# A change to a kernel

A Trainium2 kernel in raw Bass. Each change is traced through the code before it is run; then its result is given, and at the end why.

## The inputs

From the reference program:

~~~python
D_MODEL = 1024
BATCH = 1
SEQ = 512
DEPTH = 2
DEC_BATCH = 1
DEC_SEQ = 512
PAST_LEN = 128
GRID_W = 64
EPS = 1e-6
MLA_HEADS = 8
QK_NOPE = 64
QK_ROPE = 32
V_DIM = 64
Q_LORA = 256
KV_LORA = 256
ROPE_THETA = 10000.0
ATTN_BLOCK = 128
MLA_WIDTH = MLA_HEADS * V_DIM
NA_HEADS = 8
NA_DIM = 64
NA_WIN_H = 8
NA_WIN_W = 16
NA_WIDTH = NA_HEADS * NA_DIM
MIX0_WIDTH = MLA_WIDTH + NA_WIDTH
IN0_SIZES = (Q_LORA, KV_LORA, QK_ROPE, NA_WIDTH, NA_WIDTH, NA_WIDTH, MIX0_WIDTH)
IN0_WIDTH = sum(IN0_SIZES)
ML_HEADS = 4
ML_INNER = 2 * D_MODEL
ML_DIM = ML_INNER // ML_HEADS
ML_CONV = 5
QKV_BLOCK = 4
QKV_NB = ML_INNER // QKV_BLOCK
ML_CHUNK = 128
N_EVEN = (DEPTH + 1) // 2
N_ODD = DEPTH // 2
kernel_name = 'hybrid_mla_natten_mlstm_encoder'
~~~

The reference program's inputs, by name, type and shape:

~~~text
x_prompt: float32 [1, 512, 1024]
x_sample: float32 [1, 512, 1024]
c_prompt: float32 [1, 1024]
c_sample: float32 [1, 1024]
g_norm: float32 [2, 1024]
w_ada: float32 [2, 1024, 3072]
b_ada: float32 [2, 3072]
g_final: float32 [1024]
w_in0: float32 [1, 1024, 3104]
g_qlat: float32 [1, 256]
g_kvlat: float32 [1, 256]
w_uq: float32 [1, 256, 768]
w_ukv: float32 [1, 256, 1024]
na_rpb: float32 [1, 8, 15, 31]
w_out0: float32 [1, 1024, 1024]
w_in1: float32 [1, 1024, 4096]
conv_w: float32 [1, 5, 2048]
conv_b: float32 [1, 2048]
w_q: float32 [1, 512, 4, 4]
w_k: float32 [1, 512, 4, 4]
w_v: float32 [1, 512, 4, 4]
w_gate: float32 [1, 6144, 16]
b_gate: float32 [1, 16]
g_mh: float32 [1, 2048]
skip: float32 [1, 2048]
w_out1: float32 [1, 2048, 1024]
~~~

## The kernel

This version passes the check below. Parts that the changes do not touch are left out, as marked.

~~~python
import concourse.bass as bass
from concourse import mybir
F32 = mybir.dt.float32
F32R = mybir.dt.float32r
ALU = mybir.AluOpType
ACT = mybir.ActivationFunctionType
AX = mybir.AxisListType
P = 128
D = 1024
T = 512
G = 2
DC = D // P
TM = T // P
EPS = 1e-6
# ... lines 15 to 36 left out
for _n, _w in (("ident", P), ("perm", P), ("ones", P), ("cos", T), ("sin", T), ("dmf", P), ("dmb", P),
               ("sel", 8 * P), ("band", GRID_W), ("blk", 32), ("mf", 1), ("mb", 1), ("eps", 1), ("one", 1), ("mhalf", 1)):
# ... lines 39 to 47 left out
def trunk(nc, xs, vec_srcs, w_ada, w_in0, w_uq, w_ukv, rpb, w_out0, w_in1, w_q, w_k, w_v, w_gate, b_gate,
          w_out1, const_in, out):
    rpb_pad = nc.dram_tensor("rpb_pad", (HEADS * RPB_R, PADW), F32, kind="Internal").ap()
    sems = {}
    def sem(name):
        if name not in sems:
            sems[name] = nc.alloc_semaphore(name)
        return sems[name]
    free = [0]
    nc.alloc_sbuf_tensor("arena", [P, 53200], F32)
    arena_at = nc.sbuf_base - 4 * 53200
    def take(n, at=None):
        lo = free[0] if at is None else at
        if at is None:
            free[0] += (n + 7) // 8 * 8
        assert lo + n <= 53200, (lo, n)
        return nc.alloc_sbuf_tensor_at(f"at_{lo}_{n}", [P, n], F32, offset=arena_at + 4 * lo)[:, :]
    def chunks(ap, w):
        return ap.rearrange("p (c w) -> p c w", w=w)
    def take_r(name, n, at=None):
        lo = free[0] if at is None else at
        if at is None:
            free[0] += n
        assert lo + n <= 53200, (name, lo, n)
        return nc.alloc_sbuf_tensor_at(name, [P, n], F32R, offset=arena_at + 4 * lo)[:, :]
    const = take(CONST_W)
    def cst(name, rows=P):
        a, b = CONST[name]
        return const[0:rows, a:b]
    ident = cst("ident")
# ... lines 78 to 83 stand in the diff
    Gt = chunks(take(IC * P), P)
    BDv = chunks(take(IC * P), P)
    Weff = chunks(take(2 * IC * 40), 40)
    xT = chunks(take(DC * T), T)
    htmp = chunks(take(2 * T), T)
    rstd = take(T)
    warm = take(1)
    whi = take_r("w_hi", PAIRS * DC * P).rearrange("p (s k n) -> p s k n", s=PAIRS, k=DC)
    wlo = take_r("w_lo", PAIRS * DC * P).rearrange("p (s k n) -> p s k n", s=PAIRS, k=DC)
    wring = take(SLOTS * DC * P).rearrange("p (s k n) -> p s k n", s=SLOTS, k=DC)
    acc = take(T)
    LAYER = free[0]
    def at_layer():
        free[0] = LAYER
    at_layer()
    rowsA, rowsB = take(P), take(P)
    siluc = take(DC * G)
    padt = take(PADW)
    rpbt = take(32)
    Araw = take(3 * 64).rearrange("p (w c i) -> p w c i", w=3, i=4)
    X = take(3 * IC * P).rearrange("p (w c m) -> p w c m", w=3, m=P)
# ... lines 105 to 110 stand in the diff
    lat = chunks(take(4 * T), T)
    kr = take(T)
    Pt = chunks(take(3 * T, at=LAYER), T)
# ... lines 114 to 120 stand in the diff
    nak = chunks(take(4 * T), T)
    nav = chunks(take(4 * T), T)
    k_lo = free[0]
    kcat = chunks(take(8 * T), T)
    vmla = chunks(take(4 * T), T)
    nmx = take(64)
    rsum = take(64)
    rinv = take(64)
    q_lo = free[0]
    qcat = chunks(take(8 * T), T)
    otok = chunks(take(4 * D), D)
    sg0 = chunks(take(2 * T, at=LAYER), T)
    otmp = chunks(take(2 * T, at=LAYER + 2 * T), T)
    o_lo = q_lo + 8 * T
    xin = chunks(take(4 * D, at=o_lo), D)
# ... lines 136 to 141 stand in the diff
    qpe = chunks(take(2 * T, at=o_lo + 6 * T), T)
    def pair(name, hi_at, lo_at, n=DC):
        return (chunks(take_r(name + "_hi", n * T, at=hi_at), T), chunks(take_r(name + "_lo", n * T, at=lo_at), T))
    h_A = pair("h_a", k_lo, o_lo)
    h_D = pair("h_d", n_lo, n_lo + DC * T)
    o_D = pair("o_d", n_lo + 2 * DC * T, q_lo)
    assert n_lo + 3 * DC * T <= q_lo
    at_layer()
    xm = chunks(take(IC * T), T)
    xc = chunks(take(IC * T), T)
    L1 = free[0]
    sq1 = chunks(take(2 * T), T)
    lnv1 = take(T)
    utmp = chunks(take(2 * T), T)
    yconv = chunks(take(2 * T), T)
    sg1 = chunks(take(2 * T), T)
    h_E = pair("h_e", free[0], free[0] + DC * T)
    u_H = pair("u_h", LAYER, LAYER + IC * T, n=IC)
    assert free[0] + 2 * DC * T <= 53200
    free[0] = L1
    Vt = chunks(take(4 * T), T)
    kk = chunks(take(4 * T), T)
    Pd = take(2 * 1280)
    Dm = chunks(take(4 * T), T)
    Mm = chunks(take(2 * T), T)
    nf = take(T)
    hs = chunks(take(4 * T), T)
    denr = take(T)
    mrow = take(T)
    cols = take(64).rearrange("p (m k r) -> p m k r", m=4, k=2)
    den = take(8)
    bnst = take(4 * 6)
    mv = take(8).rearrange("p (m k) -> p m k", k=2)
    hrs = take(4)
    hln = take(4)
    free[0] = L1
    g_rows = [take(T, at=L1 + T * (8 + n)) for n in range(14)]
    yst = chunks(take(4 * D, at=LAYER), D)
    PS = [nc.alloc_psum_tensor(f"ps{n}", [P, T], F32) for n in range(8)]
    def ps(n):
        return PS[n][:, :]
    def va(name, n=0):
        return vecA[:, VA[name][0] + n:VA[name][0] + n + 1]
    def vb(name, n=0):
        return vecB[:, VB[name][0] + n:VB[name][0] + n + 1]
    ADA = 2 * DC
    with nc.Block() as block:
        @block.sync
        def _(sp):
            sp.dma_start(const, const_in[:, :]).then_inc(sem("p_const"), 16)
            for k, (tile, row, src) in enumerate(vec_srcs):
                t = rowsA if tile == 0 else rowsB
                n = src.shape[0]
                sp.wait_ge(sem("p_zero"), 2)
                sp.dma_start(t[row:row + n, :], src).then_inc(sem("p_rows"), 16)
            for b in range(ADA):
                l, k = divmod(b, DC)
# ... lines 199 to 208 stand in the diff
            for k, off in ((0, 0), (1, 4)):
                for d in range(2):
                    pool.dma_start(bif[4 * d:4 * d + 4, k:k + 1],
                                   b_gate[8 * d + off:8 * d + off + 4].rearrange("(n a) -> n a", a=1))\
                        .then_inc(sem("p_bg"), 16)
            pool.memset(padt[0:120, :], 0.0).then_inc(sem("p_pad0"), 1)
            pool.wait_ge(sem("p_pad0"), 1)
            lo = GRID_W - WIN_W
            pool.dma_start(rpbt[0:120, 0:RPB_C], rpb).then_inc(sem("p_rpb"), 16)
            pool.wait_ge(sem("p_rpb"), 16)
            pool.tensor_copy(padt[0:120, lo:lo + RPB_C], rpbt[0:120, 0:RPB_C][:, ::-1]).then_inc(sem("p_pad"), 1)
            pool.wait_ge(sem("p_pad"), 1)
# ... lines 221 to 226 stand in the diff
                dve.wait_ge(sem("p_ada_used"), DC * (l + 1))
                if l:
                    dve.wait_ge(sem("p_modT"), 1)
                for n in range(6):
                    dve.tensor_copy(modrow[0:G, n * T:(n + 1) * T], ps(2 + n)[32 * (n % 4):32 * (n % 4) + G]).then_inc(sem("p_modrow"), 1)
            def mod_columns(dve, l):
                dve.wait_ge(sem("p_modT"), l + 1)
                lo = VA["bada"][0] + 24 * l
                dve.tensor_tensor(mod[:, l], ps(l)[:, 0:48].rearrange("p (c g) -> p c g", g=G),
                                  vecA[:, lo:lo + 24].unsqueeze(2).to_broadcast([P, 24, G]), ALU.add)\
                    .then_inc(sem("p_mod"), 1)
            dve.memset(rowsA, 0.0).then_inc(sem("p_zero"), 1)
            dve.memset(rowsB, 0.0).then_inc(sem("p_zero"), 1)
            dve.wait_ge(sem("p_vecT"), 1)
            dve.tensor_copy(vecA, ps(0)[:, 0:P]).then_inc(sem("p_vec"), 1)
            dve.tensor_copy(vecB, ps(0)[:, P:2 * P]).then_inc(sem("p_vec"), 1)
            dve.wait_ge(sem("p_raw"), 48)
            blk = cst("blk").unsqueeze(2).to_broadcast([P, 32, 4])
            for w in range(3):
                for c in range(IC):
                    a = Araw[:, w, c, :].unsqueeze(1).to_broadcast([P, 32, 4])
                    dve.tensor_tensor(X[:, w, c, :].rearrange("p (n i) -> p n i", i=4), a, blk, ALU.mult)\
                        .then_inc(sem("p_X"), 1)
            dve.memset(Weff.rearrange("p c x -> p (c x)"), 0.0).then_inc(sem("p_weff0"), 1)
            mod_rows(dve, 0)
            mod_columns(dve, 0)
            dve.wait_ge(sem("p_weff0"), 1)
            for c in range(IC):
                dve.wait_ge(sem("p_fold"), c + 1)
                dve.tensor_copy(Gt[:, c], ps(c % 2)[:, 0:P]).then_inc(sem("p_folded"), 1)
                dve.tensor_copy(BDv[:, c], ps(c % 2)[:, P:2 * P]).then_inc(sem("p_folded"), 1)
                for k in range(2):
                    dve.tensor_copy(Weff[:, 2 * c:2 * c + 2, 32 * k:32 * k + 8].rearrange("p a (d j) -> p a d j", d=2),
                                    ps(c % 2)[:, 2 * P:2 * P + 32].rearrange("p (a d k j) -> p a d k j", a=2, d=2, k=2)
                                    [:, :, :, k, :]).then_inc(sem("p_folded"), 1)
            mod_rows(dve, 1)
            mod_columns(dve, 1)
            dve.wait_ge(sem("p_mod"), 2)
            lo = VA["gn"][0]
            for l in range(2):
                for g in range(G):
                    dve.scalar_tensor_tensor(scl[:, l, :, g], mod[:, l, DC:2 * DC, g], 1.0,
                                             vecA[:, lo + 8 * l:lo + 8 * l + 8], ALU.add, ALU.mult)\
                        .then_inc(sem("p_mod"), 1)
        @block.scalar
        def _(act):
# ... lines 273 to 278 stand in the diff
                pe.wait_ge(sem("p_silu"), 1)
                if l:
                    pe.wait_ge(sem("p_modrow"), 6)
                for k in range(DC):
                    b = DC * l + k
                    pe.wait_ge(sem(f"p_w{b % 4}"), 16 * (b // 4 + 1))
                    for n in range(6):
                        lo = 32 * (n % 4)
                        last = pe.matmul(ps(2 + n)[lo:lo + G], siluc[:, G * k:G * k + G], ada_w[:, b % 4, n * T:(n + 1) * T],
                                         start=(k == 0), stop=(k == DC - 1))
                    last.then_inc(sem("p_ada_used"), 1)
                    if between:
                        for c in range(IC // DC * k, IC // DC * (k + 1)):
                            between(c)
            def fold(c):
                if c == 0:
                    pe.wait_ge(sem("p_mod"), 1)
                    pe.wait_ge(sem("p_wg"), 16)
                    pe.wait_ge(sem("p_X"), 48)
                if c >= 2:
                    pe.wait_ge(sem("p_folded"), 4 * (c - 1))
                b = ps(c % 2)
                pe.matmul(b[:, 0:P], X[:, 1, c], X[:, 0, c], start=True, stop=True)
                pe.transpose(b[:, P:2 * P], X[:, 2, c], ident)
                pe.matmul(b[:, 2 * P:2 * P + 16], X[:, 0, c], wg[:, c], start=True, stop=False)
                pe.matmul(b[:, 2 * P:2 * P + 16], X[:, 1, c], wg[:, IC + c], start=False, stop=True)
                pe.matmul(b[:, 2 * P + 16:2 * P + 32], X[:, 2, c], wg[:, 2 * IC + c], start=True, stop=True)\
                    .then_inc(sem("p_fold"), 1)
            def ada_T(l):
                pe.wait_ge(sem("p_modrow"), 6 * (l + 1))
                for c in range(3 * DC):
                    at = G * c
                    last = pe.transpose(ps(l)[:, at:at + G], modrow[0:G, c * P:(c + 1) * P], ident[0:G, 0:G])
# ... lines 312 to 314 left out
            pe.transpose(ps(0)[:, 0:P], rowsA, ident)
            pe.transpose(ps(0)[:, P:2 * P], rowsB, ident).then_inc(sem("p_vecT"), 1)
# ... lines 317 to 321 left out
    prologue_sems = set(sems) | {"x_in"}
    def w_src(b):
# ... lines 324 to 338 left out
            return cut(w_in1, INNER + (b - B_Z) * P)
        j, half = divmod(b - B_OUT1, 2)
        return cut(w_out1[half * D:(half + 1) * D, :], j * P)
    streamed = [0]
    def stream_weights(sp, consumed_to):
        while streamed[0] < min(consumed_to + PAIRS + SLOTS, B_END):
            b = streamed[0]
            if b >= SLOTS:
                sp.wait_ge(sem("w_lo"), b - SLOTS + 1)
            sp.dma_start(wring[:, b % SLOTS], w_src(b)).then_inc(sem(f"w_in{b % SLOTS}"), 16)
            streamed[0] += 1
    def act_split(act, b):
        if b >= B_END:
            return
        act.wait_ge(sem(f"w_in{b % SLOTS}"), 16 * (b // SLOTS + 1))
        if b >= PAIRS:
            act.wait_ge(sem("blk_done"), b - PAIRS + 1)
        act.activation(whi[:, b % PAIRS], wring[:, b % SLOTS], ACT.Copy).then_inc(sem("w_hi"), 1)
    def dve_split(dve, b):
        if b >= B_END:
            return
        dve.wait_ge(sem("w_hi"), b + 1)
        dve.tensor_tensor(wlo[:, b % PAIRS], wring[:, b % SLOTS], whi[:, b % PAIRS].bitcast(F32), ALU.subtract)\
            .then_inc(sem("w_lo"), 1)
    def three(pe, o, stationary, moving, first, final):
        pe.matmul(o, stationary[0], moving[0], start=first, stop=False)
        pe.matmul(o, stationary[0], moving[1], start=False, stop=False)
# ... lines 366 to 372 stand in the diff
                pool.wait_ge(sem("sq_added"), DC * (n - 1) + c)
                pool.tensor_tensor(acc, acc, sqb[:, c % 2], ALU.add).then_inc(sem("sq_added"), 1)
    def pe_mean_square(pe, n, bank):
        pe.wait_ge(sem("sq_added"), DC * n)
# ... lines 377 to 389 stand in the diff
                    .then_inc(sem("h_scaled"), 1)
            if c >= 1:
                k = c - 1
# ... lines 393 to 400 stand in the diff
        pe.wait_ge(sem("w_lo"), b + 1)
        for k in range(DC):
            if h_use is not None:
                pe.wait_ge(sem("h_lo"), DC * h_use + k + 1)
            last = three(pe, out_ap, (whi[:, b % PAIRS, k], wlo[:, b % PAIRS, k]), (src[0][:, k], src[1][:, k]),
                         k == 0, k == DC - 1)
        last.then_inc(sem("blk_done"), 1)
    with nc.Fori(0, G) as g:
        with nc.Block() as block:
            @block.sync
            def _(sp):
                for k in range(2):
                    for dst, w, a, e in ((uq[:, k, 0:512], w_uq, 0, NOPE), (uq[:, k, 512:768], w_uq, NOPE, QK),
                                         (ukv[:, k, 0:512], w_ukv, 0, NOPE), (ukv[:, k, 512:1024], w_ukv, NOPE, NOPE + VD)):
                        src = w[k * P:(k + 1) * P, :].rearrange("p (h d) -> p h d", h=HEADS)[:, :, a:e]
                        sp.dma_start(dst.rearrange("p (h d) -> p h d", h=HEADS), src).then_inc(sem("up_in"), 16)
                stream_weights(sp, B_GATE)
            @block.tensor
# ... lines 419 to 435 stand in the diff
                    for m in range(TM):
                        last = pe.transpose(ps(7 if c % 2 else 4)[:, m * P:(m + 1) * P],
                                            navT[:, c % 2, m * P:(m + 1) * P], ident)
                    last.then_inc(sem("nav_full"), 1)
                for b in range(B_GATE):
                    if b == B_NAQK + 4:
                        for n in range(2):
                            pe.wait_ge(sem("lat_sq"), 2 * (n + 1))
# ... lines 444 to 450 stand in the diff
                    pe_project(pe, b, ps(b % 4), h_A, h_use=0 if b == 0 else None)
                token_major(B_KR - 1)
            def evacuate(copy, b):
                src = ps(b % 4)
                if b < B_NAQK:
                    return copy(lat[:, b], src, 1.0)
                if b < B_NAQK + 4:
                    return copy(naq[:, b - B_NAQK], src, NA_D ** -0.5)
                if b < B_NAV:
                    return copy(nak[:, b - B_NAQK - 4], src, 1.0)
                if b < B_KR:
                    return copy(navT[:, (b - B_NAV) % 2], src, 1.0)
                return copy(kr[0:32, :], src[0:32], 1.0)
            def evacuate_nav(eng, copy, b):
                c = b - B_NAV
                eng.wait_ge(sem("nav_full"), c + 1)
                copy(nav[:, :, c * P:(c + 1) * P], chunks(ps(7 if c % 2 else 4), P), 1.0)\
                    .then_inc(sem("nav_dve" if b % 2 else "nav_act"), 1)
            def dve_copy(o, i, s):
                return nc.vector.tensor_scalar(o, i, s, None, ALU.mult)
            def act_copy(o, i, s):
                return nc.scalar.activation(o, i, ACT.Copy, scale=s)
            @block.vector
            def _(dve):
                dve.tensor_copy(modg.rearrange("p l c -> p (l c)"),
# ... lines 476 to 489 stand in the diff
                        dve_split(dve, b + PAIRS)
                        continue
                    if b == B_NAV + 3:
                        for n, rs in enumerate((lrs[:, 0], lrs[:, 1])):
                            dve.wait_ge(sem("lat_rstd"), n + 1)
                            for c in range(2):
                                dve.scalar_tensor_tensor(lat[:, 2 * n + c], lat[:, 2 * n + c],
                                                         va("gkv" if n else "gq", c), rs, ALU.mult, ALU.mult)\
                                    .then_inc(sem("lat_ready"), 1)
                    dve.wait_ge(sem("blk_done"), b + 1)
                    if b == B_NAV + 3:
                        evacuate_nav(dve, dve_copy, b - 2)
# ... lines 502 to 518 stand in the diff
                        continue
                    if b == B_NAQK + 2:
                        for c in range(4):
                            act.wait_ge(sem("a_ev_dve" if c % 2 else "a_ev_act"), c // 2 + 1)
                            act.activation(lsq[:, c], lat[:, c], ACT.Square).then_inc(sem("lat_sq"), 1)
                    if b == B_NAV:
                        for n in range(2):
                            act.wait_ge(sem("lat_ms"), n + 1)
                            act.activation(lnl[:, n], ps(5 + n), ACT.Ln, bias=cst("eps"), scale=1.0 / LAT)\
                                .then_inc(sem("lat_ln"), 1)
                        for n in range(2):
                            act.wait_ge(sem("lat_ln"), n + 1)
                            act.activation(lrs[:, n], lnl[:, n], ACT.Exp, scale=-0.5).then_inc(sem("lat_rstd"), 1)
                    act.wait_ge(sem("blk_done"), b + 1)
                    if b >= B_NAV + 2:
                        evacuate_nav(act, act_copy, b - 2)
                    evacuate(act_copy, b).then_inc(sem("a_ev_act"), 1)
                    act_split(act, b + PAIRS)
        QS = QK ** -0.5
        J_KR, J_QPE, J_QN, J_QR, J_KN, J_V, J_END = 0, 1, 3, 7, 9, 13, 17
        with nc.Block() as block:
            def b_bank(n):
                return ps(n % 8)
            @block.scalar
            def _(act):
                for n in range(2):
                    act.wait_ge(sem("b_full"), J_QPE + n + 1)
                    act.activation(qpe[:, n], b_bank(J_QPE + n), ACT.Copy, scale=QS).then_inc(sem("b_act"), 1)
                for p in range(4):
                    act.wait_ge(sem("b_full"), J_QN + p + 1)
                    for e in range(2):
                        act.activation(qcat[0:64, 2 * p + e], b_bank(J_QN + p)[64 * e:64 * e + 64], ACT.Copy, scale=QS)\
                            .then_inc(sem("b_act"), 1)
                act.wait_ge(sem("b_kpe"), 1)
                for h in range(1, HEADS):
                    act.activation(kcat[64:96, h], kcat[64:96, 0], ACT.Copy).then_inc(sem("b_kpes"), 1)
            @block.vector
            def _(dve):
                dve.wait_ge(sem("b_full"), J_KR + 1)
                dve.tensor_tensor(t1[0:32, 2], b_bank(J_KR)[0:32], cst("sin", 32), ALU.mult).then_inc(sem("b_t1"), 1)
                dve.wait_ge(sem("b_t1"), 1)
                dve.wait_ge(sem("b_t0"), 1)
                dve.tensor_tensor(kcat[64:96, 0], t0[0:32, 2], t1[0:32, 2], ALU.add).then_inc(sem("b_kpe"), 1)
                for k in range(2):
                    dve.wait_ge(sem("b_full"), J_QR + k + 1)
                    dve.tensor_tensor(t1[:, k], b_bank(J_QR + k), cst("sin"), ALU.mult).then_inc(sem("b_t1"), 1)
                for h in range(HEADS):
# ... lines 566 to 568 left out
                    dve.tensor_tensor(qcat[64:96, h], t0[lo:lo + 32, k], t1[lo:lo + 32, k], ALU.add)\
# ... lines 570 to 579 left out
            def _(pool):
                pool.tensor_tensor(t0[0:32, 2], kr[0:32, :], cst("cos", 32), ALU.mult).then_inc(sem("b_t0"), 1)
                for k in range(2):
                    pool.wait_ge(sem("b_act"), k + 1)
                    pool.tensor_tensor(t0[:, k], qpe[:, k], cst("cos"), ALU.mult).then_inc(sem("b_t0"), 1)
            @block.sync
            def _(sp):
                sp.sem_clear(sem("x_in"))
                stream_weights(sp, B_GATE)
            @block.tensor
            def _(pe):
                pe.wait_ge(sem("up_in"), 128)
                perm0 = CONST["perm"][0]
                for n in range(J_END):
# ... lines 594 to 604 left out
                    elif J_QR <= n < J_KN:
                        pe.wait_ge(sem("b_act"), n - J_QR + 1)
                        last = pe.matmul(o, cst("perm"), qpe[:, n - J_QR], start=True, stop=True)
# ... lines 608 to 622 left out
        with nc.Block() as block:
# ... lines 624 to 626 left out
            def _(sp):
                for h in range(HEADS):
                    if h >= 2:
                        sp.wait_ge(sem("c_bias"), TM * (h - 1))
                    for rr in range(2):
                        src = bass.AP(tensor=rpb_pad.tensor, offset=h * RPB_R * PADW + (1 - rr) * PADW,
                                      ap=[[1, GRID_W], [PADW, BANDS], [1, GRID_W]])
                        sp.dma_start(T2[64 * rr:64 * rr + 64, h % 2].rearrange("p (e k) -> p e k", k=GRID_W), src)\
                            .then_inc(sem(f"t2_in{h % 2}"), 16)
                stream_weights(sp, B_GATE)
            @block.gpsimd
            def _(pool):
                band = cst("band").unsqueeze(1).to_broadcast([P, BANDS, GRID_W])
                for h in range(HEADS):
                    pool.wait_ge(sem(f"t2_in{h % 2}"), 32 * (h // 2 + 1))
                    t = T2[:, h % 2].rearrange("p (e k) -> p e k", k=GRID_W)
                    pool.tensor_tensor(t, t, band, ALU.add).then_inc(sem("t2_ready"), 1)
            @block.tensor
            def _(pe):
                for i in range(UN + LV):
                    if i < UN:
                        u, m = divmod(i, TM)
# ... lines 649 to 658 left out
                    if LT <= i < UN + LT:
# ... lines 660 to 663 left out
                        for s in range(TM):
                            last = pe.transpose(ps(2 + j % 2)[:, s * P:(s + 1) * P], Pt[:, j % 3, s * P:(s + 1) * P], ident)
                        last.then_inc(sem("c_t"), 1)
                    if i >= LV:
                        j = i - LV
                        u, m = divmod(j, TM)
# ... lines 670 to 679 left out
            def _(dve):
                for i in range(UN + LV):
                    if i < UN:
                        u, m = divmod(i, TM)
                        dve.wait_ge(sem("c_s"), i + 1)
                        src = ps(SB[i % 4])
                        if u >= HEADS:
# ... lines 687 to 694 left out
                            dve.tensor_tensor(chunks(sb[:, i % 2], GRID_W), chunks(src, GRID_W), bias, ALU.add)\
# ... lines 696 to 699 left out
                    if i >= LV:
                        j = i - LV
                        u, m = divmod(j, TM)
# ... lines 703 to 706 left out
                        dve.tensor_scalar(otok[:, m, u * VD:(u + 1) * VD], ps(4 + j % 2)[:, 0:VD], rinv[:, j:j + 1],
                                          None, ALU.mult).then_inc(sem("c_o"), 1)
            @block.scalar
            def _(act):
                for i in range(UN + LT):
                    if i < UN:
# ... lines 713 to 716 left out
                        act.activation(Pt[:, i % 3], src, ACT.Exp, bias=nmx[:, i:i + 1],
                                       accum_out=rsum[:, i:i + 1]).then_inc(sem("c_exp"), 1)
                    if i >= LT:
# ... lines 720 to 723 left out
                        act.activation(PT[:, j % 2], ps(2 + j % 2), ACT.Copy).then_inc(sem("c_ptc"), 1)
        def residual(n, b0, kblocks, src, l, sqb, pe_ready):
# ... lines 726 to 739 left out
            def on_dve(dve):
                for j in range(DC):
# ... lines 742 to 744 left out
                    dve.scalar_tensor_tensor(xT[:, j], ps(4 + j % 4), modg[:, l, 16 + j:17 + j], xT[:, j],
                                             ALU.mult, ALU.add).then_inc(sem("x_upd"), 1)
            def on_act(act):
                for j in range(DC):
# ... lines 749 to 753 left out
                    act.activation(sqb[:, j % 2], xT[:, j], ACT.Square).then_inc(sem("sq_done"), 1)
            return on_pe, on_dve, on_act
        with nc.Block() as block:
            d_pe, d_dve, d_act = residual(1, B_OUT0, 1, o_D, 0, sq, lambda pe: pe.wait_ge(sem("d_o"), DC))
            @block.sync
            def _(sp):
                stream_weights(sp, B_XM)
            @block.gpsimd
            def _(pool):
                pool_squares(pool, 1, sq)
            @block.tensor
            def _(pe):
                for c in range(DC):
                    if c >= 2:
                        pe.wait_ge(sem("d_tmp"), c - 1)
                    for m in range(TM):
                        pe.transpose(ps(c % 2)[:, m * P:(m + 1) * P], otok[:, m, c * P:(c + 1) * P], ident)
# ... lines 771 to 773 left out
            def _(act):
                act_h(act, 1, 0, h_D)
                for c in range(DC):
# ... lines 777 to 780 left out
                    act.activation(o_D[0][:, c], otmp[:, c % 2], ACT.Copy).then_inc(sem("d_hi"), 1)
                d_act(act)
            @block.vector
            def _(dve):
                dve_h(dve, 1, 0, h_D)
                for c in range(DC):
# ... lines 787 to 789 left out
                    dve.tensor_tensor(otmp[:, c % 2], ps(c % 2), sg0[:, c % 2], ALU.mult).then_inc(sem("d_tmp"), 1)
# ... lines 791 to 803 left out
        def act_up(act):
            act_rstd(act, 1, 0, lnv1)
            act_h(act, 2, 1, h_E)
            for c in range(IC + 1):
                if c < IC:
                    act.wait_ge(sem("blk_done"), B_XM + c + 1)
                    act.activation(xm[:, c], ps(E_BANK + c % 3), ACT.Copy).then_inc(sem("e_xm"), 1)
# ... lines 811 to 815 left out
        def dve_up(dve):
            dve.wait_ge(sem("rstd_done"), 2)
            dve_h(dve, 2, 1, h_E)
            for c in range(IC):
# ... lines 820 to 823 left out
                dve.tensor_scalar(y, src, vb("convw", 2 * IC + c), None, ALU.mult).then_inc(sem("e_conv"), 1)
                for n, t in enumerate((0, 1, 3, 4)):
# ... lines 826 to 828 left out
                    dve.scalar_tensor_tensor(y[:, lo:hi], src[:, lo + d:hi + d], vb("convw", t * IC + c),
                                             y[:, lo:hi], ALU.mult, ALU.add).then_inc(sem("e_conv"), 1)
# ... lines 831 to 839 left out
        def pe_gate_columns(pe):
            pe.wait_ge(sem("f_fl"), 1)
            for m in range(TM):
                pe.transpose(ps(3)[:, 16 * m:16 * m + 8], gA[:, m * P:(m + 1) * P], ident[0:8, 0:8])
                last = pe.transpose(ps(3)[:, 16 * m + 8:16 * m + 16], gFl[:, m * P:(m + 1) * P], ident[0:8, 0:8])
            last.then_inc(sem("f_cols"), 1)
            pe.wait_ge(sem("f_colc"), 1)
        def act_gates(act):
# ... lines 848 to 850 left out
            act.activation(gL, gE, ACT.Ln, bias=cst("one", 8)).then_inc(sem("f_act"), 1)
# ... lines 852 to 854 left out
        def dve_gates(dve, meanwhile):
# ... lines 856 to 860 left out
            def blend(o, fwd, bwd):
                link(dve.tensor_scalar(o, fwd, cst("mf", 8), None, ALU.mult))
                link(dve.scalar_tensor_tensor(o, bwd, cst("mb", 8), o, ALU.mult, ALU.add))
            dve.memset(gOnes, 1.0)
            dve.wait_ge(sem("f_pre"), 1)
            link(dve.tensor_scalar(gF, ps(GATE_BANK)[32:40], bif[0:8, 1:2], None, ALU.add))
            dve.scalar_tensor_tensor(gE, gF, -1.0, gF, ALU.mult, ALU.max).then_inc(sem("f_abs"), 1)
            dve.tensor_scalar(gI, ps(GATE_BANK)[0:8], bif[0:8, 0:1], None, ALU.add).then_inc(sem("f_gI"), 1)
# ... lines 869 to 872 left out
            dve.tensor_tensor_scan(gBf, gOnes, gLF, 0.0, ALU.mult, ALU.add)
            link(dve.tensor_tensor_scan(gBr[:, ::-1], gOnes, gLF[:, ::-1], 0.0, ALU.mult, ALU.add))
            blend(gB, gBf, gBr)
            link(dve.tensor_tensor(gA, gI, gB, ALU.subtract))
            dve.tensor_tensor_scan(gMf, gOnes, gA, 0.0, ALU.mult, ALU.max)
            link(dve.tensor_tensor_scan(gMr[:, ::-1], gOnes, gA[:, ::-1], 0.0, ALU.mult, ALU.max))
            blend(mrow[0:8, :], gMf, gMr)
            dve.tensor_tensor(gBM, gB, mrow[0:8, :], ALU.add).then_inc(sem("f_bm"), 1)
# ... lines 881 to 888 left out
        with nc.Block() as block:
            @block.sync
            def _(sp):
                stream_weights(sp, B_Z)
            @block.gpsimd
            def _(pool):
                for h in range(ML_H):
                    pool.wait_ge(sem("g_s"), 4 * h + 4)
                    for c in range(HC):
                        n = h * HC + c
                        pool.tensor_scalar(xc[:, n], xc[:, n], vb("skip", n), None, ALU.mult)\
                            .then_inc(sem("g_skx"), 1)
                    pool.wait_ge(sem("g_mv"), 4 * h + 4)
                    pool.tensor_scalar(hln, mv[:, :, 1], cst("eps"), None, ALU.add).then_inc(sem("g_ln"), 1)
                    pool.wait_ge(sem("g_ln"), h + 1)
                    pool.tensor_tensor(hrs, hln, cst("mhalf").to_broadcast([P, TM]), ALU.pow).then_inc(sem("g_rs"), 1)
            @block.tensor
            def _(pe):
# ... lines 907 to 956 left out
                def values(h):
# ... lines 958 to 965 left out
                    for n in range(TM):
                        for d in range(2):
                            j = n if d == 0 else TM - 1 - n
                            lo, hi = span(d, j)
                            last = pe.matmul(ps(2 + d)[32 * d:32 * d + 1, lo:hi], cst("ones")[:, 0:1], Pw(d, j),
                                             start=(n == 0), stop=(n == TM - 1))
                    last.then_inc(sem("g_denr"), 1)
                    for m in range(TM):
# ... lines 974 to 978 left out
                        if m == 0:
                            pe.wait_ge(sem("g_denc"), 2 * h + 2)
                            for d in range(2):
                                for k in range(TM):
                                    last = pe.transpose(ps(2 + d)[:, k:k + 1], denr[32 * d:32 * d + 1, k * P:(k + 1) * P],
                                                        cst("ones")[32 * d:32 * d + 1, 0:1])
                            last.then_inc(sem("g_denf"), 1)
                def back(h):
                    pe.wait_ge(sem("g_hn"), 4 * h + 4)
                    for c in range(HC):
# ... lines 989 to 993 left out
                        for m in range(TM):
                            last = pe.transpose(ps(c % 2)[:, m * P:(m + 1) * P], hs[:, m, c * P:(c + 1) * P], ident)
# ... lines 996 to 1009 left out
            def _(act):
                def copy_v(h):
                    for m in range(4):
# ... lines 1013 to 1015 left out
                        act.activation(Vt[:, m], ps(m % 2), ACT.Copy).then_inc(sem("g_v"), 1)
# ... lines 1017 to 1020 left out
                for h in range(ML_H):
# ... lines 1022 to 1037 left out
                    for m in range(TM):
# ... lines 1039 to 1041 left out
                        act.activation(nf, ps(4 + 2 * (m % 2)), ACT.Copy, scale=den[:, m:m + 1]).then_inc(sem("g_nf"), 1)
# ... lines 1043 to 1045 left out
            def _(dve):
# ... lines 1047 to 1057 left out
                def maxima(h):
                    dve.wait_ge(sem("g_mf"), h + 1)
                    for d in range(2):
                        mask = cst("dmb" if d else "dmf").unsqueeze(1).to_broadcast([P, TM, P])
                        dve.tensor_tensor(chunks(Mm[:, d], P), chunks(ps(2 + d), P), mask, ALU.add)\
# ... lines 1063 to 1066 left out
                for h in range(ML_H):
                    nD = 14 * h
                    for j in range(TM):
# ... lines 1070 to 1072 left out
                        for d in range(2):
                            lo, hi = span(d, j)
                            dve.scalar_tensor_tensor(Pw(d, j), ps(4 + j)[:, lo:hi], ML_D ** -0.5,
                                                     Dm[:, 2 * (j % 2) + d, lo:hi], ALU.mult, ALU.mult)\
# ... lines 1077 to 1083 left out
                    for d in range(2):
                        dd = den[:, TM * d:TM * d + TM]
                        link(dve.scalar_tensor_tensor(dd, ps(2 + d)[:, 0:TM], -1.0, cols[:, :, 1, 4 * d + h],
                                                      ALU.mult, ALU.max))
# ... lines 1088 to 1090 left out
                    for m in range(TM):
# ... lines 1092 to 1094 left out
                        dve.scalar_tensor_tensor(hs[:, m], ps(4 + 2 * (m % 2) + 1), den[:, 4 + m:5 + m], nf,
                                                 ALU.mult, ALU.add).then_inc(sem("g_hs"), 1)
# ... lines 1097 to 1101 left out
                    for m in range(TM):
                        dve.tensor_scalar(hs[:, m], hs[:, m], mv[:, m, 0:1], hrs[:, m:m + 1], ALU.subtract, ALU.mult)\
# ... lines 1104 to 1107 left out
                    for c in range(HC):
# ... lines 1109 to 1111 left out
                        dve.scalar_tensor_tensor(xm[:, n], ps(c % 2), vb("gmh", n), xc[:, n], ALU.mult, ALU.add)\
                            .then_inc(sem("g_u"), 1)
        with nc.Block() as block:
            h_pe, h_dve, h_act = residual(2, B_OUT1, 2, u_H, 1, sq1, lambda pe: pe.wait_ge(sem("h_u"), IC))
            @block.sync
            def _(sp):
                stream_weights(sp, B_END)
                sp.wait_ge(sem("blk_done"), B_OUT1)
                for m in range(TM):
                    sp.dma_start(xin[:, m], xs[G - 1, m * P:(m + 1) * P, :]).then_inc(sem("x_in"), 16)
# ... lines 1122 to 1132 left out
            def _(act):
                act_h(act, 3, 1, h_E)
                for c in range(IC):
# ... lines 1136 to 1139 left out
                    act.activation(u_H[0][:, c], utmp[:, c % 2], ACT.Copy).then_inc(sem("h_uhi"), 1)
                h_act(act)
            @block.vector
            def _(dve):
                dve_h(dve, 3, 1, h_E)
                for c in range(IC):
# ... lines 1146 to 1148 left out
                    dve.tensor_tensor(utmp[:, c % 2], xm[:, c], sg1[:, c % 2], ALU.mult).then_inc(sem("h_tmp"), 1)
# ... lines 1150 to 1154 left out
        with nc.Block() as block:
            @block.scalar
            def _(act):
                act_rstd(act, 2, 0, lnv1)
                for n in range(0, 8, 2):
                    act.wait_ge(sem("i_full"), n + 1)
                    act.activation(yst[:, n // 2, 0:T], ps(1 + n % 4), ACT.Copy).then_inc(sem("i_ev_act"), 1)
            @block.vector
            def _(dve):
                dve.wait_ge(sem("rstd_done"), 3)
                for c in range(DC):
                    dve.scalar_tensor_tensor(xT[:, c], xT[:, c], va("gfin", c), rstd, ALU.mult, ALU.mult)\
                        .then_inc(sem("y_scaled"), 1)
                for n in range(1, 8, 2):
                    dve.wait_ge(sem("i_full"), n + 1)
                    dve.tensor_copy(yst[:, n // 2, T:D], ps(1 + n % 4)).then_inc(sem("i_ev_dve"), 1)
            @block.tensor
            def _(pe):
                for n in range(8):
# ... lines 1174 to 1177 left out
                    m, half = divmod(n, 2)
                    for c in range(4):
                        last = pe.transpose(ps(1 + n % 4)[:, c * P:(c + 1) * P], xT[:, 4 * half + c, m * P:(m + 1) * P], ident)
                    last.then_inc(sem("i_full"), 1)
            @block.sync
            def _(sp):
                for m in range(TM):
                    sp.wait_ge(sem("i_ev_act"), m + 1)
                    sp.wait_ge(sem("i_ev_dve"), m + 1)
                    sp.dma_start(out[bass.ds(g, 1), m * P:(m + 1) * P, :].rearrange("a p d -> p (a d)"), yst[:, m])\
                        .then_inc(sem("y_out"), 16)
                sp.wait_ge(sem("y_out"), 16 * TM)
                sp.wait_ge(sem("x_in"), 16 * TM)
# ... lines 1191 to 1194 left out
def constants():
# ... lines 1196 to 1200 left out
    put("ident", np.eye(P))
# ... lines 1202 to 1207 left out
    put("ones", 1.0)
# ... lines 1209 to 1225 left out
    put("eps", EPS)
    put("one", 1.0)
    put("mhalf", -0.5)
    return c
def kernel(**inputs):
# ... lines 1231 to 1234 left out
    arrays = {
        "xs": np.stack([a["x_prompt"][0], a["x_sample"][0]]),
# ... lines 1237 to 1248 left out
    out = nc.dram_tensor("out", (G, T, D), F32, kind="ExternalOutput").ap()
# ... lines 1250 to 1253 left out
    trunk(nc, t["xs"], rows, t["w_ada"], t["w_in0"], t["w_uq"], t["w_ukv"], t["rpb"], t["w_out0"], t["w_in1"],
# ... lines 1255 to 1258 left out
~~~

## The check

Each version is built for the chip and then run in the instruction-level simulator with its race detector on. The run must end, and the outputs must be finite and agree with the reference within bounds. A version can fail by a data race, a semaphore race, a deadlock, NaN or inf, wrong values, a read of memory that it has not written, or a refusal by the build. The simulator fills memory that was never written with NaN and refuses most reads of bytes that still belong to an earlier tile. The race detector takes semaphore waits and drains, with what follows from them, as order. Queue order serves between TensorE's matmuls and transposes, except in the row-tile case below; on another engine it does not order a compute instruction's write after an earlier compute instruction's read, whatever the distance. It also counts as data races, when nothing orders them, two engines on one PSUM bank and 32-partition quadrant, reads included; two matmuls from different row tiles of one tiling mode into one bank and quadrant; and two Pool instructions in which different Q7 cores both read or both write the same 16 partitions, the cores being counted from each operand's start partition. A wait on an engine's compute instruction covers its earlier compute instructions. Most reads of SBUF or PSUM bytes last written under another tensor's name are refused, padding included.

## Change 1, to the kernel above

~~~diff
--- before.py
+++ after.py
@@ -78,6 +78,8 @@
     vecA, vecB = take(P), take(P)
     mod = take(2 * 24 * G).rearrange("p (l c g) -> p l c g", l=2, g=G)
     scl = take(2 * DC * G).rearrange("p (l c g) -> p l c g", l=2, g=G)
+    rsx = take(TM * G).rearrange("p (m g) -> p m g", g=G)
+    rsg = take(TM)
     modg = take(2 * 24).rearrange("p (l c) -> p l c", l=2)
     sclg = take(2 * DC).rearrange("p (l c) -> p l c", l=2)
     bif = take(2)
@@ -105,6 +107,9 @@
     wg = chunks(take(3 * IC * 16), 16)
     ada_w = chunks(take(4 * 3 * D), 3 * D)
     modrow = take(3 * D)
+    x1 = chunks(take(D), D)
+    xsq = take(D)
+    ssx = take(TM * G).rearrange("p (m g) -> p m g", g=G)
     at_layer()
     uq = chunks(take(2 * 768), 768)
     ukv = chunks(take(2 * 1024), 1024)
@@ -114,7 +119,7 @@
     PT = chunks(take(2 * T, at=LAYER + 3 * T), T)
     T2 = chunks(take(2 * 896, at=LAYER + 5 * T), 896)
     sb = chunks(take(2 * T, at=LAYER + 5 * T + 2 * 896), T)
-    sq = chunks(take(4 * T), T)
+    sq = chunks(take(2 * T), T)
     lnv = take(T)
     n_lo = free[0]
     naq = chunks(take(4 * T), T)
@@ -136,6 +141,7 @@
     t0 = chunks(take(3 * T, at=o_lo), T)
     t1 = chunks(take(3 * T, at=o_lo + 3 * T), T)
     lsq = chunks(take(4 * T, at=q_lo), T)
+    dg = take(T, at=q_lo)
     navT = chunks(take(2 * T, at=n_lo + 3 * 4 * T + 8 * T), T)
     lnl = chunks(take(2 * T, at=q_lo + 4 * T), T)
     lrs = chunks(take(2 * T, at=q_lo + 6 * T), T)
@@ -199,10 +205,10 @@
                 if b >= 4:
                     sp.wait_ge(sem("p_ada_used"), b - 3)
                 sp.dma_start(ada_w[:, b % 4], w_ada[l, k * P:(k + 1) * P, :]).then_inc(sem(f"p_w{b % 4}"), 16)
-            for m in range(TM):
-                sp.dma_start(xin[:, m], xs[0, m * P:(m + 1) * P, :]).then_inc(sem("x_in"), 16)
         @block.gpsimd
         def _(pool):
+            for m in range(TM):
+                pool.dma_start(xin[:, m], xs[0, m * P:(m + 1) * P, :]).then_inc(sem("x_in"), 16)
             for w, src in enumerate((w_q, w_k, w_v)):
                 pool.dma_start(Araw[:, w], src.rearrange("(c n) o i -> (n o) c i", n=32)).then_inc(sem("p_raw"), 16)
             pool.dma_start(wg, w_gate.rearrange("(c p) n -> p c n", p=P)).then_inc(sem("p_wg"), 16)
@@ -221,6 +227,15 @@
             pool.dma_start(rpb_pad, padt[0:120, :]).then_inc(sem("p_pads"), 16)
             pool.wait_ge(sem("p_pads"), 16)
             pool.wait_ge(sem("p_bg"), 64)
+            for m in range(TM):
+                pool.wait_ge(sem("p_ssx"), TM + m)
+                pool.dma_start(x1[:, 0], xs[1, m * P:(m + 1) * P, :]).then_inc(sem("p_x1"), 16)
+            pool.wait_ge(sem("p_ssx"), G * TM)
+            flat = rsx.rearrange("p m g -> p (m g)")
+            pool.tensor_scalar(flat, ssx.rearrange("p m g -> p (m g)"), 1.0 / D, EPS, ALU.mult, ALU.add)\
+                .then_inc(sem("p_rsx"), 1)
+            pool.wait_ge(sem("p_rsx"), 1)
+            pool.tensor_tensor(flat, flat, cst("mhalf").to_broadcast([P, TM * G]), ALU.pow).then_inc(sem("p_rsx"), 1)
         @block.vector
         def _(dve):
             def mod_rows(dve, l):
@@ -273,6 +288,15 @@
             act.wait_ge(sem("p_vec"), 1)
             act.activation(siluc.rearrange("p (k g) -> p g k", g=G),
                            vecA[:, 0:16].rearrange("p (g k) -> p g k", g=G), ACT.Silu).then_inc(sem("p_silu"), 1)
+            act.wait_ge(sem("x_in"), 16 * TM)
+            for n in range(G * TM):
+                g_, m = divmod(n, TM)
+                if n:
+                    act.wait_ge(sem("p_ssx"), n)
+                if g_:
+                    act.wait_ge(sem("p_x1"), 16 * (m + 1))
+                act.activation(xsq, x1[:, 0] if g_ else xin[:, m], ACT.Square, accum_out=ssx[:, m, g_:g_ + 1])\
+                    .then_inc(sem("p_ssx"), 1)
         @block.tensor
         def _(pe):
             def ada(l, between=None):
@@ -366,7 +390,7 @@
         return pe.matmul(o, stationary[1], moving[0], start=False, stop=final)
     def pool_squares(pool, n, sqb):
         for c in range(DC):
-            pool.wait_ge(sem("sq_done"), DC * n + c + 1)
+            pool.wait_ge(sem("sq_done"), DC * (n - 1) + c + 1)
             if c == 0:
                 pool.tensor_copy(acc, sqb[:, 0]).then_inc(sem("sq_added"), 1)
             else:
@@ -377,13 +401,15 @@
         pe.matmul(ps(bank), cst("ones"), acc, start=True, stop=True).then_inc(sem("ms_full"), 1)
     def act_rstd(act, n, bank, ln_t):
         act.activation(warm, cst("one"), ACT.Ln).then_inc(sem("warm"), 1)
-        act.wait_ge(sem("ms_full"), n + 1)
+        act.wait_ge(sem("ms_full"), n)
         act.activation(ln_t, ps(bank), ACT.Ln, bias=cst("eps"), scale=1.0 / D).then_inc(sem("ln_done"), 1)
-        act.wait_ge(sem("ln_done"), n + 1)
+        act.wait_ge(sem("ln_done"), n)
         act.activation(rstd, ln_t, ACT.Exp, scale=-0.5).then_inc(sem("rstd_done"), 1)
     def dve_h(dve, n, l, h):
         for c in range(DC + 1):
             if c < DC:
+                if n == 0:
+                    dve.wait_ge(sem("xT_copied"), c + 1)
                 if c >= 2:
                     dve.wait_ge(sem("h_lo"), DC * n + c - 1)
                 dve.scalar_tensor_tensor(htmp[:, c % 2], xT[:, c], sclg[:, l, c:c + 1], rstd, ALU.mult, ALU.mult)\
@@ -393,8 +419,8 @@
                 dve.wait_ge(sem("h_hi"), DC * n + k + 1)
                 dve.scalar_tensor_tensor(h[1][:, k], htmp[:, k % 2], modg[:, l, k:k + 1], h[0][:, k].bitcast(F32),
                                          ALU.add, ALU.subtract).then_inc(sem("h_lo"), 1)
-    def act_h(act, n, l, h):
-        for c in range(DC):
+    def act_h(act, n, l, h, which=range(DC)):
+        for c in which:
             act.wait_ge(sem("h_scaled"), DC * n + c + 1)
             act.activation(h[0][:, c], htmp[:, c % 2], ACT.Identity, bias=modg[:, l, c:c + 1]).then_inc(sem("h_hi"), 1)
     def pe_project(pe, b, out_ap, src, h_use=None):
@@ -419,17 +445,18 @@
             def _(pe):
                 pe.wait_ge(sem("x_in"), 16 * TM)
                 for c in range(DC):
+                    if c == 2:
+                        pe.wait_ge(sem("dg_ready"), TM)
+                        pe.matmul(ps(4), cst("ones"), dg, start=True, stop=True).then_inc(sem("rs_full"), 1)
                     if c >= 4:
                         pe.wait_ge(sem("xT_copied"), c - 3)
                     for m in range(TM):
                         last = pe.transpose(ps(c % 4)[:, m * P:(m + 1) * P], xin[:, m, c * P:(c + 1) * P], ident)
                     last.then_inc(sem("xT_full"), 1)
-                for c in range(DC):
-                    pe.wait_ge(sem("sq_done"), c + 1)
-                    last = pe.matmul(ps(4), cst("ones"), sq[:, c % 4], start=(c == 0), stop=(c == DC - 1))
-                    last.then_inc(sem("ms_full") if c == DC - 1 else sem("sq_summed"), 1)
                 def token_major(b):
                     c = b - B_NAV
+                    if c == 0:
+                        pe.wait_ge(sem("rstd_done"), 1)
                     pe.wait_ge(sem("a_ev_act" if b % 2 == 0 else "a_ev_dve"), b // 2 + 1)
                     if c >= 2:
                         pe.wait_ge(sem("nav_act" if b % 2 == 0 else "nav_dve"), 1)
@@ -444,7 +471,9 @@
                             for c in range(2):
                                 last = pe.matmul(ps(5 + n), cst("ones"), lsq[:, 2 * n + c], start=(c == 0), stop=(c == 1))
                             last.then_inc(sem("lat_ms"), 1)
-                    if b >= 4:
+                    if b < 4:
+                        pe.wait_ge(sem("xT_copied"), DC - 4 + b + 1)
+                    else:
                         pe.wait_ge(sem("a_ev_act" if b % 2 == 0 else "a_ev_dve"), (b - 4) // 2 + 1)
                     if b >= B_NAV + 2:
                         token_major(b - 2)
@@ -476,14 +505,16 @@
                                 mod[:, :, :, bass.ds(g, 1)].rearrange("p l c a -> p (l c a)")).then_inc(sem("modg"), 1)
                 dve.tensor_copy(sclg.rearrange("p l c -> p (l c)"),
                                 scl[:, :, :, bass.ds(g, 1)].rearrange("p l c a -> p (l c a)")).then_inc(sem("modg"), 1)
-                for c in range(DC):
-                    dve.wait_ge(sem("xT_full"), c + 1)
-                    dve.tensor_copy(xT[:, c], ps(c % 4)).then_inc(sem("xT_copied"), 1)
-                dve.wait_ge(sem("xT_copied"), DC)
-                dve.wait_ge(sem("modg"), 2)
+                dve.tensor_copy(rsg, rsx[:, :, bass.ds(g, 1)].rearrange("p m a -> p (m a)")).then_inc(sem("modg"), 1)
+                dve.wait_ge(sem("modg"), 3)
+                for m in range(TM):
+                    dve.tensor_scalar(dg[:, m * P:(m + 1) * P], ident, rsg[:, m:m + 1], None, ALU.mult)\
+                        .then_inc(sem("dg_ready"), 1)
+                dve.wait_ge(sem("rs_full"), 1)
+                dve.tensor_copy(rstd, ps(4)).then_inc(sem("rstd_done"), 1)
+                dve.wait_ge(sem("rstd_done"), 1)
                 for b in range(PAIRS):
                     dve_split(dve, b)
-                dve.wait_ge(sem("rstd_done"), 1)
                 dve_h(dve, 0, 0, h_A)
                 for b in range(B_GATE):
                     if b % 2 == 0:
@@ -502,17 +533,19 @@
                     evacuate(dve_copy, b).then_inc(sem("a_ev_dve"), 1)
                     dve_split(dve, b + PAIRS)
                 evacuate_nav(dve, dve_copy, B_KR - 1)
+            def act_x(act, c):
+                act.wait_ge(sem("xT_full"), c + 1)
+                act.activation(xT[:, c], ps(c % 4), ACT.Copy).then_inc(sem("xT_copied"), 1)
             @block.scalar
             def _(act):
-                for c in range(DC):
-                    act.wait_ge(sem("xT_copied"), c + 1)
-                    if c >= 4:
-                        act.wait_ge(sem("sq_summed"), c - 3)
-                    act.activation(sq[:, c % 4], xT[:, c], ACT.Square).then_inc(sem("sq_done"), 1)
+                for c in range(3):
+                    act_x(act, c)
                 for b in range(PAIRS):
                     act_split(act, b)
-                act_rstd(act, 0, 4, lnv)
-                act_h(act, 0, 0, h_A)
+                for c in range(DC):
+                    if c + 3 < DC:
+                        act_x(act, c + 3)
+                    act_h(act, 0, 0, h_A, (c,))
                 for b in range(B_GATE):
                     if b % 2:
                         act_split(act, b + PAIRS)
~~~

### Trace

1. Hunks in order.
- New `rsx` (8 words), `rsg` (4, padded to 8) above `LAYER`.
- Prologue layout gains `x1` (1024), `xsq` (1024), `ssx` (8) after `modrow`.
- `sq` shrinks from 4T to 2T, so everything after it moves down 1024 words.
- `dg` (512) at `q_lo`.
- The `xin` load moves from sync to Pool.
- Pool loads `x1` and forms `rsx` (`p_x1`, `p_ssx`, `p_rsx`). ACT squares rows of `xin` and `x1` into `xsq`, sum into `ssx`.
- Counts of `sq_done`, `ms_full`, `ln_done` drop by one round.
- `dve_h` waits per chunk on `xT_copied`. `act_h` takes `which`.
- PE: matmul of `dg` into bank 4 at c == 2, mean-square loop gone, waits added at `token_major` and b < 4.
- DVE builds `dg` and copies `rstd`; ACT copies `xT` from banks 0..3.

2. Prologue layout in words from `LAYER`. rowsA and rowsB reach 256, `siluc` (8*2) 272, `padt` about 400 (PADW's line is left out; the windows need 127 columns, padded to 128). Then `rpbt` 432, `Araw` 624, `X` (3*16*128; IC = 16 agrees with `p_X` 48) 6768, `wg` 7536, `ada_w` 19824, `modrow` 22896. New: `x1` 22896..23920, `xsq` 23920..24944, `ssx` 24944..24952.

3. Loop layout from `LAYER`. `uq` 1536, `ukv` 3584, `lat` 5632, `kr` 6144. `Pt`, `PT`, `T2`, `sb` use `at=`. `sq` 7168, `lnv` 7680 = n_lo. `naq` 9728, `nak` 11776, `nav` 13824 = k_lo, `kcat` 17920, `vmla` 19968, three 64s 20160 = q_lo. The assert `n_lo + 3 * DC * T <= q_lo` gives 19968 <= 20160, so it holds. `o_lo = q_lo + 8 * T` = 24256, and `xin` is 24256..28352.

4. Does the prologue scratch touch `xin`? `xsq` ends at 24944, past 24256: 688 words are shared. `ssx` takes the next 8. These are `xin[:, 0]` columns 0..695. With the old `sq` of 4T, `o_lo` would be 25280 and clear of 24952; the shrink moves it down into them. A PADW somewhat different from 128 cannot remove a 696-word overlap, since it needs at least 127.

5. What happens there? Pool DMAs fill `xin`; ACT executes `act.wait_ge(sem("x_in"), 16 * TM)`. At n=0 it reads `xin[:, 0]` element i and writes address 23920+i, which is xin element i-336, already streamed. The sum is probably right. From n=0 to n=7, each trip rewrites `xsq`, so xin[0] columns 0..687 hold squares, and columns 688..695 hold sums. Nothing reloads `xin` before the loop; the reload stands in the last block but one of each trip.

6. Are those overlapping writes a race inside the prologue? DMA against ACT is ordered by `x_in` at 64. ACT against ACT: `act.wait_ge(sem("p_ssx"), n)`. Pool reads `ssx` after `p_ssx` 8. Everything is ordered, so no race appears here.

7. First loop trip, g=0: PE waits `x_in` 64 (already met) and, at c=0, m=0, transposes `xin[:, 0, 0:128]`. Those bytes were last written under `xsq`'s tensor, named by offset and size 1024, against xin's 4096. The check refuses most such reads. This occurs at PE's first instruction of the loop, on every schedule, and is likely refused.

8. Prologue chain for a hang: Pool waits `p_ssx` 4+m before loading `x1`; ACT n=4+m waits `p_ssx` 4+m and `p_x1` 16(m+1). For m=0: 4 and 16; for m=3: 7 and 64. One DMA is in flight on `p_x1` at a time. `p_ssx` 8 frees Pool for `rsx`; `mhalf` is read with pow on Pool over SBUF, as elsewhere in the kernel. No cycle.

9. Loop, bank 4: PE waits `dg_ready` 4 before the matmul; DVE copies after `rs_full` 1; `token_major(B_NAV)` waits `rstd_done` 1 before transposing into bank 4. Closed. Banks 0..3: PE c>=4 waits `xT_copied` c-3; `pe_project` b<4 waits `xT_copied` 5+b, covering ACT's last read of that bank. Closed.

10. Removed waits: DVE formerly held `xT_copied` DC before `dve_h`. `h_A` lo lies at `o_lo`, over `xin`. lo[0] covers xin[0] columns 0..511 (c=0..3). It waits `h_hi` 1, which ACT issues after `act_x(3)`, hence after `xT_full` 4: ordered. lo[1] covers columns 512..1023 (c=4..7). It waits `h_hi` 2, issued after `act_x(4)`, which shows only `xT_full` 5. Transposes c=5, 6, 7 still read `xin[:, 0, 640:1024]`, and no wait reaches them. That is a second fault, a write-after-read race between DVE and PE, later in the same block.

11. Progress of the new interleave: ACT copies chunks 0..2, splits weights, then alternates `act_x(c+3)` and `act_h(c)`. DVE needs `xT_copied` c+1, at c=3 already 4. PE c=7 needs `xT_copied` 4, given before `act_h(0)`. No hang. `htmp` keeps its `h_lo` wait.

12. Counts later on: `rstd_done` is 1 from DVE, then ACT raises it to 2 and 3, matching the printed waits. `ln_done` and `ms_full` run 1, 2. `pool_squares(1)` waits `sq_done` 1..8, as no earlier squares exist. `modg` goes to 3 before `rsg` is used. These close.

13. Weighing: the `xsq`/`ssx` overlap makes PE's first loop transpose read another tensor's bytes, certain and earliest. The unordered lo[1] write would be met only afterwards. The forecast is a refused read at the first transpose of `xin`; the race is the alternative report.

Verdict before the run: it reads memory that it has not written, or goes out of bounds (chance of passing: 3 in 100).

### Result

The version failed with a data race.

~~~text
RaceCondition: Single-core race (core 0)
WRITE(h_a_lo_115) without proper synchronization with prior op READ(at_46216_4096_105) which is PE instruction #248, but this WRITE is only synchronized with PE instructions through #247.
Prior Instruction I-817 :  PE Matmult wait:S[xT_copied]>=2 out=[dt.float32@ps1_set:[[512, 128], [1, 128]]] in=[dt.float32@at_0_2789_49_set:[[2789, 128], [1, 128]], dt.float32@at_46216_4096_105_set+640:[[4096, 128], [1, 128]]] start_tensor_calc=True stop_tensor_calc=True is_transpose=True tile_size=(128, 128) tile_position=(0, 0) 
Current Instruction I-1345 : DVE TensorScalarPtr wait:S[h_hi]>=2 out=[dt.float32r@h_a_lo_115_set+512:[[4096, 128], [1, 512]]] in=[dt.float32@at_12736_1024_63_set+512:[[1024, 128], [1, 512]], dt.float32@at_3192_48_56_set+1:[[48, 128], [1, 1]], dt.float32@h_a_hi_114_set+512:[[4096, 128], [1, 512]]] op0=AluOpType.add reverse0=False op1=AluOpType.subtract reverse1=False apply_transpose=False is_tensor_scalar_addr=False is_scalar_tensor_tensor=True is_tensor_tensor_scan=False negate_second_output=False  update:S[h_lo]++1
~~~

## Trying a fix

Step 10: the write `h_a_lo_115`+512 is lo[1] under `h_hi` 2; the read `at_46216_4096_105`+640, PE #248, is transpose c=5, m=0. Order reaches #247 only. Lo[1] must await `xT_full` DC. Step 4's `xsq` and `ssx` overlap with `xin` also needs curing.

~~~diff
--- before.py
+++ after.py
@@ -109,5 +109,5 @@
     modrow = take(3 * D)
     x1 = chunks(take(D), D)
-    xsq = take(D)
+    xsq = htmp.rearrange("p c w -> p (c w)")
     ssx = take(TM * G).rearrange("p (m g) -> p m g", g=G)
     at_layer()
@@ -417,4 +417,6 @@
             if c >= 1:
                 k = c - 1
+                if n == 0 and k == 1:
+                    dve.wait_ge(sem("xT_full"), DC)
                 dve.wait_ge(sem("h_hi"), DC * n + k + 1)
                 dve.scalar_tensor_tensor(h[1][:, k], htmp[:, k % 2], modg[:, l, k:k + 1], h[0][:, k].bitcast(F32),
~~~

`xT_full` DC orders every transpose before lo[1] and all later lo writes; lo[0] is already covered by `act_x(3)`. PE c=7 needs only `xT_copied` 4, given before `act_h(0)`, so no cycle forms. `htmp` has the 1024 words that `xsq` needs and is rewritten before its loop reads. `ssx` then ends at LAYER+23928, below `xin` at LAYER+24256. The remaining risk lies in left-out lines or another hidden race. Chance of passing: 85 in 100.

The patched version stopped with an error in the simulator.

~~~text
RuntimeError: Attempt to update semaphore #108 x_in but it's being used by a software dma
~~~

### A second try, on top of the first

The race on `h_a_lo_115` is no longer reported; another fault of the change, which it hid, now shows. The message names semaphore #108 `x_in`, owned by a software DMA, but not the refused instruction. The change moved the first `xin` load to Pool, whose four DMAs raise `x_in` to 64 as software DMAs. Later SP updates the same semaphore: `sp.sem_clear(sem("x_in"))` in the second block of each trip, and the four `sp.dma_start(xin[:, m], ...)` of the reload. The clear comes first in order, and the reload would mix both kinds. The loads need one kind of queue. Issuing the first four from SP, right after `const` and ahead of the weight waits, restores this and keeps the load early. Other Pool DMA semaphores on printed lines have no second user.

~~~diff
--- before.py
+++ after.py
@@ -196,4 +196,6 @@
         def _(sp):
             sp.dma_start(const, const_in[:, :]).then_inc(sem("p_const"), 16)
+            for m in range(TM):
+                sp.dma_start(xin[:, m], xs[0, m * P:(m + 1) * P, :]).then_inc(sem("x_in"), 16)
             for k, (tile, row, src) in enumerate(vec_srcs):
                 t = rowsA if tile == 0 else rowsB
@@ -208,6 +210,4 @@
         @block.gpsimd
         def _(pool):
-            for m in range(TM):
-                pool.dma_start(xin[:, m], xs[0, m * P:(m + 1) * P, :]).then_inc(sem("x_in"), 16)
             for w, src in enumerate((w_q, w_k, w_v)):
                 pool.dma_start(Araw[:, w], src.rearrange("(c n) o i -> (n o) c i", n=32)).then_inc(sem("p_raw"), 16)
~~~

Every increment and clear of `x_in` now comes from SP, as in the passing kernel, and the count stays 64. The loads wait on nothing, so ACT's wait for 64 cannot close a cycle with `p_ada_used`. No prologue tile on printed lines shares `xin`'s bytes once `xsq` is in `htmp`. What remains is a later fault in blocks not yet reached, such as a shifted count on a left-out line. Chance of passing: 86 in 100.

The patched version passed the check.

The run confirms that the version as patched, not run on a chip, passes. The wait cures the race at the point where lo[1] needs it, and SP's loads give `x_in` one kind of DMA again. The patch gives up the move of the `xin` load to Pool, and DVE no longer writes lo[1] while transposes remain. No run tested the `xsq` hunk alone, so it rests on the addresses.

## Why change 1 failed

For the race, the check's rule decides: only waits and drains, with what follows from them, give order between engines. Before the change, DVE's waits for `xT_copied` DC and for `rstd_done` 1 protected the `xin` reads. The Trainium skill's architecture overview calls unsynchronised concurrent access a real hazard, so a chip could transpose overwritten tokens; whether its timing does is not run.

The second fault has its own rule, which the run of the first try showed: the simulator refuses a hardware DMA's update of a semaphore that a software DMA is using. By the Trainium skill's DMA page, a DMA issued from Pool is a software one and a DMA issued from SP a hardware one. Before the change, every load counted on `x_in` came from SP, so SP could raise it. Whether a chip would fail on the mixed use is not run.

The trace in hindsight. Step 10 found the exact pair, down to column 640, but missed lo[3]: `h_hi` 4 proves only `xT_full` 7, and c=7 still reads `xin[:, 1, 896:1024]`. The same wait covers it, since DVE writes lo[3] after lo[1].

Step 13 went wrong: step 7's "This occurs at PE's first instruction of the loop, on every schedule" was taken as a read that the check refuses, yet PE had already reached transpose c=5 when the race was reported. The overlap itself recounts correctly: with `xin` at 46216, `LAYER` is 21960, so `xsq` is 45880 to 46903 and shares 688 words, and `ssx` shares 8, if `padt` takes the 128 words that step 2 assumes for the left-out PADW. Why the read was not refused is not shown; the check's text says only that most such reads are. The message does not deny the overlap. Without the move of `xsq`, by the addresses, the first trip would transpose squares in place of tokens, on a chip too (not run).

Steps 1 and 6 noted the load's move to Pool and its order by `x_in`. No step asked who else updates `x_in`, so the semaphore fault that stopped the first try went unseen.

To carry over. When a whole-tensor wait is split per chunk, recount for every aliased output chunk which input chunks its semaphore value proves read. When a DMA moves to another engine, look at every other update of its semaphore, clears included. If one version holds several faults, do not assume which the checker reports first.
